# A change to a kernel

A Trainium2 kernel in raw Bass. Each change is traced through the code before it is run; then its result is given, and at the end why.

## The inputs

From the reference program:

~~~python
D_MODEL = 1024
BATCH = 1
SEQ = 256
DEPTH = 2
N_EVEN = (DEPTH + 1) // 2
N_ODD = DEPTH // 2
A_HEADS = 8
A_HEAD_DIM = 64
A_WIDTH = A_HEADS * A_HEAD_DIM
MOBA_BLOCK = 256
MOBA_TOPK = 3
Q_CHUNK = 64
ROPE_THETA = 10000.0
B_HEADS = 8
B_HEAD_K = 32
B_HEAD_V = 64
B_KEY_WIDTH = B_HEADS * B_HEAD_K
B_VAL_WIDTH = B_HEADS * B_HEAD_V
GLA_GATE_RANK = 16
GLA_GATE_NORM = 16.0
GLA_CHUNK = 64
MIX_WIDTH = A_WIDTH + B_VAL_WIDTH
EVEN_PROJ = 3 * A_WIDTH + 2 * B_KEY_WIDTH + B_VAL_WIDTH + GLA_GATE_RANK + B_VAL_WIDTH
EVEN_SPLITS = (
    A_WIDTH,
    2 * A_WIDTH,
    3 * A_WIDTH,
    3 * A_WIDTH + B_KEY_WIDTH,
    3 * A_WIDTH + 2 * B_KEY_WIDTH,
    3 * A_WIDTH + 2 * B_KEY_WIDTH + B_VAL_WIDTH,
    3 * A_WIDTH + 2 * B_KEY_WIDTH + B_VAL_WIDTH + GLA_GATE_RANK,
)
D_RNN = D_MODEL
RG_BLOCKS = 4
RG_BLOCK_W = D_RNN // RG_BLOCKS
RG_CONV = 4
LRU_C = 8.0
D_FF = 3 * D_MODEL
FFN_CONV = 3
NORM_EPS = 1e-6
NEG_INF = -1e30
_first_inputs = first_inputs
CHUNK = 64
def setup_inputs(seed=0):
    out = dict(first_inputs(seed))
    for name, value in second_inputs(seed + 1).items():
        if name != "x":
            out[name + "_2"] = value
    return out
def setup_inputs(seed=0):
    import zlib
    import numpy as np
    out = dict(_drawn_inputs(seed))
    spreads = {}
    factors = {'ffn_norm_g': 4.688,
     'od_b_a': 200.0,
     'od_b_x': 200.0,
     'ffn1_pre_2': 3.134,
     'ffn1_post_2': 4.589,
     'b_gate_2': 35.186,
     'b_pool_group_2': 8.0,
     'pool_scale_2': 10.591,
     'ffn2_pre_2': 3.468,
     'ffn2_post_2': 5.11,
     'od_conv_b': 49.92,
     'od_w_a': 39.024,
     'od_w_x': 24.424,
     'od_lambda': 35.2,
     'mix_post_2': 2.769,
     'od_w_in': 8.0,
     'od_conv_w': 8.0,
     'od_w_out': 8.0}
    for name, (base, spread) in spreads.items():
        noise = np.random.default_rng([zlib.crc32(name.encode()), seed]).standard_normal(out[name].shape)
        drawn = base * np.exp(spread * noise) if base else spread * noise
        out[name] = __import__('jax').numpy.asarray(drawn.astype(out[name].dtype))
    for name, factor in factors.items():
        out[name] = (out[name] * factor).astype(out[name].dtype)
    return out
~~~

## The kernel

This version passes the check below. Parts that the changes do not touch are left out, as marked.

~~~python
from contextlib import ExitStack
import numpy as np
import concourse.bass as bass
from concourse import mybir
from concourse.alu_op_type import AluOpType as ALU
F32 = mybir.dt.float32
F32R = mybir.dt.float32r
U32 = mybir.dt.uint32
ACT = mybir.ActivationFunctionType
AX_X = mybir.AxisListType.X
P = 128
T = 256
D = 1024
KT = D // P
EPS = 1e-6
HEADS = 8
FF1 = 3072 // P
FF2 = 2816 // P
# ... lines 19 to 24 stand in the diff
AWAKE = 6
MEAN_AT = 4
WIDE = ("upA", "upB")
FIRST = [("ev_in", 13, 13), ("ev_out", 4, 4), ("up0", FF1, FF1), ("down0", 12, 7),
         ("od_xr", 4, 4), ("od_gate0", 1, 1), ("od_ax", 2, 0), ("od_gate", 3, 3), ("od_out", 4, 4),
         ("up1", FF1, FF1), ("down1", 12, 7)]
LAYER = [("upA", FF2, 2 * FF2 - NARROW), ("downA", 12, 7), ("bg", 4, 4), ("pool_in", 4, 4), ("cv", 8, 8),
         ("gates", 8, 8), ("conv_out", 4, 4), ("pool", 1, 4), ("pool_out", 4, 4),
         ("w_o", 4, 4), ("upB", FF2, 2 * FF2 - NARROW), ("downB", 12, 7)]
C0, E0 = {}, {}
_c = _e = 0
for _name, _nc, _ne in FIRST:
    C0[_name], E0[_name] = _c, _e
    _c, _e = _c + _nc, _e + _ne
FIRST_CHUNKS = _c
for _name, _nc, _ne in LAYER:
    C0[_name], E0[_name] = _c, _e
    _c, _e = _c + _nc, _e + _ne
LAYER_CHUNKS = _c - FIRST_CHUNKS
LAYER_EVENTS = sum(n for _, _, n in LAYER)
BANKS = 4
SPLIT, AXBANKS = 5, (4, 5, 6, 7)
OUT_STAGES = ["ev_out", "down0", "od_out", "down1", "downA", "w_o", "downB"]
POST_STAGES = OUT_STAGES[4:]
HALF_STAGES = ["down0", "down1", "downA", "downB"]
CHUNKS = FIRST_CHUNKS + LAYERS2 * LAYER_CHUNKS
STREAM = CHUNKS + RING
PAR1 = {}
_at = 0
for _name, _n in [("mix0", 8), ("mix1", 8), ("ffn0", 8), ("ffn1", 8), ("final", 8), ("bgk", 2),
                  ("glag", 4), ("odw", 32), ("odb", 8), ("ba", 8), ("bx", 8), ("lam", 8),
                  ("cw0", 144), ("cb0", 48), ("cw1", 144), ("cb1", 48)]:
    PAR1[_name] = _at
    _at += _n
NPAR1 = _at
PAR2 = {}
_at = 0
for _name, _n in [("nextA", 8), ("preA", 8), ("postA", 8), ("mpre", 8), ("mpost", 8), ("preB", 8),
                  ("postB", 8), ("bgate", 16), ("cw", 24), ("bp", 8), ("ps", 8)]:
    PAR2[_name] = _at
    _at += _n
NPAR2 = _at
SCR = 48
Q_, K_, V_, BQ, BK, BV, BOG, GK = 0, 4, 8, 12, 14, 16, 20, 24
WGK, COS, SIN, PERM, ROT = 25, 26, 27, 28, 30
PROB, VT, MBMASK, LVMASK = 26, 38, 42, 44
PT, OB = 0, 8
MBUF, EBUF, QD, DECAY, APART = 0, 4, 8, 12, 24
EV_TILES = (BQ, BK, GK, Q_, Q_ + 2, K_, K_ + 2, BV, BV + 2, BOG, BOG + 2, V_, V_ + 2)
EV_GK, EV_Q = 2, 3
PRE, ACC, GEL, HID, HB = 0, 8, 16, 20, 24
YA, PIN, GA, GP, PRE2, ACC2, UU, INV = 0, 8, 16, 24, 32, 38, 41, 44
WIN, DIFF = 16, 20
XC, GB, RR, II, TMP = 0, 8, 16, 24, 32
class Signal:
    def __init__(self, sem, per_layer=0, base=0):
        self.sem, self.per_layer, self.base = sem, per_layer, base
    def count(self, n, layer=0):
        return self.sem, self.base + n + layer * self.per_layer
    def one(self):
        return self.sem, 1
class Steps:
    def __init__(self, sem, names):
        self.sem, self.names, self.at = sem, names, 0
        assert len(set(names)) == len(names)
    def after(self, name, layer=0):
        n = self.names.index(name) + 1
        return self.sem, n + layer * len(self.names)
    def did(self, name):
        assert self.names[self.at % len(self.names)] == name, (self.names[self.at % len(self.names)], name)
        self.at += 1
        return self.sem, 1
class Relay:
    def __init__(self, sem, names):
        self.sem, self.names = sem, names
    def after(self, name, layer=0):
        return self.sem, self.names.index(name) + 1 + layer * len(self.names)
    def one(self):
        return self.sem, 1
class Chunk:
    def __init__(self, phase, n, layer=0):
        self.n, self.buf, self.phase, self.layer = n, n % 3, phase, layer
        self.number = C0[phase] + n + layer * LAYER_CHUNKS
        self.slot = self.number % RING
        self.wide = phase in WIDE and n >= NARROW
        self.event = E0[phase] + n + layer * LAYER_EVENTS + (n - NARROW if self.wide else 0)
        self.bank = self.event % BANKS
        self.last = self.event + 1 if self.wide else self.event
def chunks(phase, count, layer=0, done=0):
    return [Chunk(phase, n, layer) for n in range(done, count)]
def program(nc, x_in, stream, par1_in, par2_in, ev_const, mask_const, mats, inv_in, out):
    with ExitStack() as ctx:
        def sb(name, shape, dt=F32):
            return ctx.enter_context(nc.sbuf_tensor(name, shape, dt))
        def sem(name):
            return ctx.enter_context(nc.semaphore(name))
        raw = sb("w_raw", [P, RAWS, BLOCKS * P])
        w_hi = sb("w_hi", [P, RING, BLOCKS * P], F32R)
        w_lo = sb("w_lo", [P, RING, BLOCKS * P], F32R)
        x = sb("x_resid", [P, KT, T])
        xs = sb("x_split", [P, KT, 2, T], F32R)
        with nc.sbuf_tensor("h_first", [P, 16, T], F32), nc.sbuf_tensor("h_spare", [P, 32, T], F32) as spare:
            pass
        hs = sb("h_split", [P, FF1, 2, T], F32R)
        scr = sb("scratch", [P, SCR, T])
        apart = sb("squares", [P, 4, T])
        sqb = apart[:, 0:2, :]
        sqacc = sb("square_sum", [P, 2, T])
        rinv = sb("inv_rms", [P, T])
        mat = sb("matrices", [P, 3, P])
        par1 = sb("params1", [P, NPAR1])
        par2all = sb("params2", [P, LAYERS2, NPAR2])
        small = sb("small", [P, 88])
        ps = ctx.enter_context(nc.psum_tensor("psum", [P, 8, 512], F32))
        IDENT, ONES, HEADONES = mat[:, 0, :], mat[:, 1, :], mat[:, 2, :]
        eps = small[:, 0:1]
        RINV = ps[:, 6, 0:T]
        STAT = ps[:, 7, 0:2]
        MEAN, MEAN_NEXT = ps[:, 4, 0:T], ps[:, 6, 0:T]
        RMS, UNRMS = apart[:, 2, :], apart[:, 3, :]
        eps_squared = small[:, 2:3]
        final_pre = small[:, 80:88]
        def S(a, n=1):
            return scr[:, a:a + n, :]
        def S1(a):
            return scr[:, a, :]
# ... lines 151 to 156 stand in the diff
        pair_taken = sem("psum_pair_taken")
# ... lines 158 to 164 stand in the diff
        halved = sem("post_gains_halved")
        def round_chunk(act, n):
            if n < CHUNKS:
                act.wait_ge(landed[n % RAWS], n // RAWS * 16 + 16)
                act.activation(w_hi[:, n % RING, :], raw[:, n % RAWS, :], ACT.Copy).then_inc(hi_ready, 1)
        def refill_hi(act, c):
            round_chunk(act, c.number + RING)
        def rest_chunk(dve, n):
            if n < CHUNKS:
                dve.wait_ge(hi_ready, n + 1)
                dve.tensor_tensor(w_lo[:, n % RING, :], raw[:, n % RAWS, :], w_hi[:, n % RING, :].bitcast(F32),
                                  ALU.subtract).then_inc(lo_ready, 1)
        def refill_lo(dve, c):
            rest_chunk(dve, c.number + RING - 1)
        def tile(bank_, m):
            return ps[:, bank_, m * T:(m + 1) * T]
        def multiply(pe, c, tiles_, src, k0, nk, first, last, ready=None, blk0=0, signal=None, hooks={}):
            for k in range(nk):
                if ready is not None:
                    pe.wait_ge(*ready(k0 + k))
                for m, dst in enumerate(tiles_):
                    b = (blk0 + k * 2 + m) * P
                    opens = first and k == 0 and (m == 0 or dst is not tiles_[0] and first == "apart")
                    pe.matmul(dst, w_hi[:, c.slot, b:b + P], src[:, k0 + k, 0, :], start=opens, stop=False)
                    pe.matmul(dst, w_hi[:, c.slot, b:b + P], src[:, k0 + k, 1, :], start=False, stop=False)
                    done = pe.matmul(dst, w_lo[:, c.slot, b:b + P], src[:, k0 + k, 0, :], start=False,
                                     stop=last and k == nk - 1 and m == len(tiles_) - 1)
                if k in hooks:
                    hooks[k]()
            if signal is not None:
                done.then_inc(*signal)
        def multiply_wide(pe, c, banks, src, k0, nk, first, last, ready=None, hooks={}):
            for k in range(nk):
                if ready is not None:
                    pe.wait_ge(*ready(k0 + k))
                for m, bank_ in enumerate(banks):
                    b = (k * 2 + m) * P
                    pe.matmul(ps[:, bank_, :], w_hi[:, c.slot, b:b + P],
                              src[:, k0 + k, :, :].rearrange("p a t -> p (a t)"),
                              start=first and k == 0, stop=False)
                    done = pe.matmul(tile(bank_, 0), w_lo[:, c.slot, b:b + P], src[:, k0 + k, 0, :],
                                     start=False, stop=last and k == nk - 1)
                if k in hooks:
                    hooks[k]()
            done.then_inc(chunk_done, 1)
        def pair_tiles(bank_):
            return [tile(bank_, 0), tile(bank_, 1)]
        def alternating(pe, first, second, src, nk, hi, lo, k0=0):
            both = (first, second)
            for c in both:
                pe.wait_ge(pair_taken, c.event + 1)
                pe.wait_ge(lo_ready, c.number + 1)
            for k in range(nk):
                pe.wait_ge(*hi(k0 + k))
                for c in both:
                    for m in range(2):
                        b = (k * 2 + m) * P
                        for w in (w_hi, w_lo):
                            pe.matmul(tile(c.bank, m), w[:, c.slot, b:b + P], src[:, k0 + k, 0, :],
                                      start=k == 0 and m == 0 and w is w_hi, stop=False)
            for k in range(nk):
                pe.wait_ge(*lo(k0 + k))
                for c in both:
                    for m in range(2):
                        b = (k * 2 + m) * P
                        done = pe.matmul(tile(c.bank, m), w_hi[:, c.slot, b:b + P], src[:, k0 + k, 1, :],
                                         start=False, stop=k == nk - 1 and m == 1)
                    if k == nk - 1:
                        done.then_inc(chunk_done, 1)
        def bank(pair, tiles=2):
            return ps[:, pair, 0:tiles * T].rearrange("p (m t) -> p m t", m=tiles)
# ... lines 236 to 262 left out
        def mean_pe(pe, tr, summed, l):
            pe.wait_ge(*summed)
            pe.matmul(MEAN_NEXT, ONES, tr["total"], start=True, stop=True).then_inc(*tr["stat"].one())
# ... lines 266 to 304 left out
        def split_hi(act, tr, gain, k):
            act.activation(xs[:, bass.ds(k, 1), 0, :], x[:, bass.ds(k, 1), :], ACT.Copy,
                           scale=gain[:, bass.ds(k, 1)]).then_inc(*tr["hi"].one())
        def split_lo(dve, tr, gain, k, l):
            dve.wait_ge(*tr["hi"].count(k + 1, l))
            dve.scalar_tensor_tensor(out=xs[:, bass.ds(k, 1), 1, :], in0=x[:, bass.ds(k, 1), :],
                                     scalar=gain[:, bass.ds(k, 1)],
                                     in1=xs[:, bass.ds(k, 1), 0, :].bitcast(F32),
                                     op0=ALU.mult, op1=ALU.subtract).then_inc(*tr["lo"].one())
        def pre_pe(pe, phases, tr, summed, l, mean=lambda: None, mean_at=0):
            for ph, n in phases:
                done = 0
                if ph == phases[0][0]:
# ... lines 318 to 321 left out
                    pe.wait_ge(lo_ready, c.number + 1)
                    whole(pe, c, hooks={mean_at: lambda: mean_pe(pe, tr, summed, l), 2: mean})
                    done = 3
                whole_pe(pe, ph, n, l, done)
        def whole_pe(pe, ph, n, l, done=0):
            for c in chunks(ph, n, l, done):
                pe.wait_ge(pair_taken, c.last + 1)
                pe.wait_ge(lo_ready, c.number + 1)
                whole(pe, c)
        def whole(pe, c, hooks={}):
            if c.wide:
                multiply_wide(pe, c, (c.bank, c.bank + 1), xs, 0, KT, True, True, hooks=hooks)
            else:
                multiply(pe, c, pair_tiles(c.bank), xs, 0, KT, True, True, signal=(chunk_done, 1), hooks=hooks)
# ... lines 336 to 425 left out
        def out_pe(pe, phase, per, src, nk, hi, lo, l, k0=0, tr=None, post=None, done=2):
            if per == 1 and done == 2:
                alternating(pe, Chunk(phase, 0, l), Chunk(phase, 1, l), src, nk, hi, lo, k0)
            for g, cs, pair, event in groups(phase, per, l):
                if per == 1 and g < done:
                    continue
                if per > 1 and g < 3:
                    pe.wait_ge(pair_taken, event + 2)
                    for q, c in enumerate(cs):
                        pe.wait_ge(lo_ready, c.number + 1)
# ... lines 436 to 441 left out
                for q, c in enumerate(cs):
                    pe.wait_ge(lo_ready, c.number + 1)
# ... lines 444 to 448 left out
        def tile_by_tile(pe, c, both, src, k0, nk, first, ready, tr, post, l, have=0):
            for m, dst in enumerate(both):
                for k in range(have, nk):
                    pe.wait_ge(*ready(k0 + k))
                    b = (k * 2 + m) * P
                    pe.matmul(dst, w_hi[:, c.slot, b:b + P], src[:, k0 + k, 0, :],
                              start=bool(first) and k == 0, stop=False)
                    pe.matmul(dst, w_hi[:, c.slot, b:b + P], src[:, k0 + k, 1, :], start=False, stop=False)
                    done = pe.matmul(dst, w_lo[:, c.slot, b:b + P], src[:, k0 + k, 0, :], start=False,
# ... lines 458 to 590 left out
        def up_act(act, phase, n, tr, func, conv, pre, l, final=None):
# ... lines 592 to 596 left out
            def hi(c, prev):
                s = (c.slot - prev) % RING
                act.wait_ge(*tr["hidden"].count(c.n + 1 - prev, l))
                act.activation(hs[:, bass.ds(c.n - prev, 1), 0, :], S(HID + s), ACT.Copy)\
# ... lines 601 to 609 left out
            for c in chunks(phase, n, l):
                at = c.n
                act.wait_ge(chunk_done, c.number + 1)
                if c.wide:
                    act.activation(S(ACC + 2 * c.slot, 2), ps[:, c.bank:c.bank + 2, T:2 * T], ACT.Copy)\
# ... lines 615 to 642 left out
        def up_dve(dve, phase, n, tr, conv, pre, l, post=None):
# ... lines 644 to 648 left out
            def lo(c, prev):
                s = (c.slot - prev) % RING
                dve.wait_ge(*tr["hi"].count(c.n + 1 - prev, l))
                dve.tensor_tensor(hs[:, bass.ds(c.n - prev, 1), 1, :], S(HID + s),
                                  hs[:, bass.ds(c.n - prev, 1), 0, :].bitcast(F32), ALU.subtract)\
# ... lines 654 to 700 left out
        def up_pool(pool, phase, n, tr, l):
# ... lines 702 to 707 left out
            def lo(c, prev):
                s = (c.slot - prev) % RING
                pool.wait_ge(*tr["hi"].count(c.n + 1 - prev, l))
                pool.tensor_tensor(hs[:, bass.ds(c.n - prev, 1), 1, :], S(HID + s),
                                   hs[:, bass.ds(c.n - prev, 1), 0, :].bitcast(F32), ALU.subtract)\
# ... lines 713 to 731 left out
        N = {n: pre_tracks(n, n in ("normA", "normM", "normB")) for n in
             ("mixnorm0", "ffnnorm0", "mixnorm1", "ffnnorm1", "normA", "normM", "normB")}
# ... lines 734 to 749 left out
        start_dve = Steps(sem("start_dve"), ["eps"] + [f"acc{g}" for g in range(1, 4)] + ["fold"])
# ... lines 751 to 879 left out
        def attention_pe(pe):
# ... lines 881 to 932 left out
            pe.wait_ge(lo_ready, c.number + 1)
# ... lines 934 to 937 left out
        def attended_pe(pe, g, k0, nk):
            c = Chunk("ev_out", g)
            pe.wait_ge(pair_taken, c.event + 1)
            pe.wait_ge(lo_ready, c.number + 1)
            multiply(pe, c, pair_tiles(c.bank), hs, k0, nk, k0 == 0, False, blk0=2 * k0)
        def attended_tile_pe(pe, c, m, dst):
            for k in range(4):
                b = (k * 2 + m) * P
                pe.matmul(dst, w_hi[:, c.slot, b:b + P], hs[:, k, 0, :], start=k == 0, stop=False)
                pe.matmul(dst, w_hi[:, c.slot, b:b + P], hs[:, k, 1, :], start=False, stop=False)
                pe.matmul(dst, w_lo[:, c.slot, b:b + P], hs[:, k, 0, :], start=False, stop=False)
# ... lines 949 to 992 left out
        def attention_act(act):
# ... lines 994 to 996 left out
            for t, half_ in enumerate("ab"):
                act.wait_ge(*ev_pe.after(f"lv7{half_}"))
                for b in range(2):
                    ins = act.activation(decay[0:64, 4 * t:4 * t + 4, 2 * b * P + 64:2 * b * P + P],
                                         level(t, b)[0:64, :].rearrange("p (h x) -> p h x", h=4), ACT.Copy)
# ... lines 1002 to 1007 left out
            for t, half_ in enumerate("ab"):
                act.wait_ge(*ev_pe.after(f"lv8{half_}"))
                act.activation(decay[:, 4 * t:4 * t + 4, P:2 * P], ps[:, 4 + t, :].rearrange("p (h t) -> p h t", h=4),
                               ACT.Copy).then_inc(*ev_act.did(f"sel8{half_}"))
            act.activation(S(BOG, 4), S(BOG, 4), ACT.Silu).then_inc(*ev_act.did("silu"))
            act.wait_ge(*ev_pe.after("bvT"))
            act.activation(apart[:, :, :].rearrange("p (a b) t -> p a (b t)", a=2), ps[:, 6:8, :], ACT.Copy)\
               .then_inc(*ev_act.did("bvt"))
            act.wait_ge(*ev_pe.after("vT"))
            act.activation(vt, ps[:, 6:8, :], ACT.Copy).then_inc(*ev_act.did("vt"))
            pt = S(PT, 12).rearrange("p a t -> p (a t)").rearrange("p (h c) -> p h c", h=HEADS)
            act.wait_ge(*ev_pe.after("pTa"))
            act.activation(pt[:, 0:4, :], ps[:, 0:4, 0:3 * P], ACT.Copy).then_inc(*ev_act.did("pt"))
            act.activation(small[:, 6:7], eps, ACT.Sqrt)
            act.wait_ge(*ev_pe.after("pv"))
            act.activation(hs[:, 0:4, 0, :], ps[:, 0:4, 0:T], ACT.Copy).then_inc(*ev_act.did("ohi"))
# ... lines 1024 to 1028 left out
            act.activation(hs[:, 4:8, 0, :], S(OB, 4), ACT.Copy).then_inc(*ev_act.did("ghi"))
        def odd_act(act):
# ... lines 1031 to 1041 left out
            def xr_high(g):
                act.wait_ge(*od_dve.after(f"b3_{g}"))
                act.activation(hs[:, 8 + 2 * g:10 + 2 * g, 0, :], S(XC + 2 * g, 2), ACT.Copy)\
# ... lines 1045 to 1058 left out
            def high(h):
                act.wait_ge(*od_dve.after(f"y{h}"))
                act.activation(hs[:, 2 * h:2 * h + 2, 0, :], S(GB + 2 * h, 2), ACT.Copy)\
# ... lines 1062 to 1115 left out
        def hybrid_act(act, l):
            def pooled_hi(g):
                act.wait_ge(*pool_diff.count(g + 1, l))
                act.activation(hs[:, 8 + 2 * g:10 + 2 * g, 0, :], S(DIFF, 2), ACT.Copy)\
# ... lines 1120 to 1132 left out
            def hi(c, prev):
                s = (c.n - prev) % 3
                act.wait_ge(*cv["z"].count(c.n + 1 - prev, l))
                act.activation(hs[:, bass.ds(c.n - prev, 1), 0, :], S(ACC2 + s), ACT.Copy)\
                   .then_inc(*cv["hi"].one())
            def tap2(c, prev):
                s = (c.n - prev) % 3
                act.wait_ge(*cv["u"].count(c.n + 1 - prev, l))
                act.activation(S1(ACC2 + s), S1(UU + s), ACT.Copy,
# ... lines 1142 to 1170 left out
            for g in G4:
# ... lines 1172 to 1176 left out
                act.activation(hs[:, 16 + 2 * g:18 + 2 * g, 0, :], S(PRE2 + 2 * pair, 2), ACT.Copy)\
                   .then_inc(*PL["hi"].one())
            for g in G4:
# ... lines 1180 to 1183 left out
                act.activation(hs[:, 2 * g:2 * g + 2, 0, :], S(YA + 2 * g, 2), ACT.Copy)\
# ... lines 1185 to 1245 left out
        def boundary(dve, i):
# ... lines 1247 to 1252 left out
            dve.tensor_tensor(E[:, :, 0, :], F[:, :, 0, n - 1:n].to_broadcast([P, T // n, n]), F[:, :, 0, :],
                              ALU.subtract).then_inc(*V.did(f"al{i}"))
# ... lines 1255 to 1317 left out
        def attention_dve(dve):
# ... lines 1319 to 1340 left out
            dve.tensor_tensor(hs[:, 0:4, 1, :], ps[:, 0:4, 0:T], hs[:, 0:4, 0, :].bitcast(F32), ALU.subtract)\
# ... lines 1342 to 1349 left out
            rest_chunk(dve, C0["ev_out"] + 3)
# ... lines 1351 to 1359 left out
            dve.tensor_tensor(hs[:, 4:8, 1, :], S(OB, 4), hs[:, 4:8, 0, :].bitcast(F32), ALU.subtract)\
               .then_inc(*V.did("glo"))
        def odd_dve(dve):
# ... lines 1363 to 1379 left out
            def xr_low(g):
                dve.wait_ge(*od_act.after(f"hi{g}"))
                dve.tensor_tensor(hs[:, 8 + 2 * g:10 + 2 * g, 1, :], S(XC + 2 * g, 2),
                                  hs[:, 8 + 2 * g:10 + 2 * g, 0, :].bitcast(F32), ALU.subtract)\
# ... lines 1384 to 1438 left out
            def lo(h):
                dve.wait_ge(*od_act.after(f"yhi{h}"))
                dve.tensor_tensor(hs[:, 2 * h:2 * h + 2, 1, :], S(GB + 2 * h, 2),
                                  hs[:, 2 * h:2 * h + 2, 0, :].bitcast(F32), ALU.subtract)\
# ... lines 1443 to 1458 left out
        def pool_means(pool, l):
            for g in G4:
# ... lines 1461 to 1465 left out
                pool.tensor_tensor(S(DIFF, 2), S(DIFF, 2), pair, ALU.subtract).then_inc(*pool_diff.one())
        def hybrid_dve(dve, l):
            def pooled_lo(g):
                dve.wait_ge(*pool_act.after(f"phi{g}", l))
                dve.tensor_tensor(hs[:, 8 + 2 * g:10 + 2 * g, 1, :], S(DIFF, 2),
                                  hs[:, 8 + 2 * g:10 + 2 * g, 0, :].bitcast(F32), ALU.subtract)\
# ... lines 1472 to 1512 left out
                dve.tensor_tensor(S(ACC2 + s), S(ACC2 + s), scr[:, bass.ds(n + YA, 1), :], ALU.mult)\
                   .then_inc(*cv["z"].one())
            def lo(c, prev):
                s = (c.n - prev) % 3
                dve.wait_ge(*cv["hi"].count(c.n + 1 - prev, l))
                dve.tensor_tensor(hs[:, bass.ds(c.n - prev, 1), 1, :], S(ACC2 + s),
                                  hs[:, bass.ds(c.n - prev, 1), 0, :].bitcast(F32), ALU.subtract)\
                   .then_inc(*cv["lo"].one())
            for known in range(8):
                c = Chunk("cv", known, l)
                if known == 1:
                    pooled_lo(3)
                take_scaled(dve, c, S(PRE2 + 2 * c.buf, 2))
                refill_lo(dve, c)
                dve.wait_ge(*taken(c.event))
                dve.tensor_tensor(S1(UU + c.buf), S1(PRE2 + 2 * c.buf), S1(PRE2 + 2 * c.buf + 1), ALU.mult)\
                   .then_inc(*cv["u"].one())
                if known >= 1:
                    conv(c, 1)
                if known >= 2:
                    lo(c, 2)
            conv(c, 0)
            lo(c, 1)
            lo(c, 0)
            for n in range(8):
                c = Chunk("gates", n, l)
                take_scaled(dve, c, S(PRE2 + 2 * c.buf, 2))
                refill_lo(dve, c)
            for g in G4:
                c = Chunk("conv_out", g, l)
                dve.wait_ge(chunk_done, c.number + 1)
                if g == 0:
                    dve.wait_ge(*gate_sig.count(16, l))
                dve.tensor_tensor(S(YA + 2 * g, 2), bank(c.bank), S(GA + 2 * g, 2), ALU.mult)\
                   .then_inc(pair_taken, 1)
                refill_lo(dve, c)
            c = Chunk("pool", 0, l)
            for g in G4:
                pair = g % 3
                if g == 3:
                    dve.wait_ge(chunk_done, c.number + 1)
                else:
                    dve.wait_ge(*pool_step.count(g + 1, l))
                for t in range(2):
                    k = 2 * g + t
                    ins = dve.tensor_scalar(S1(PRE2 + 2 * pair + t), tile((E0["pool"] + g + l * LAYER_EVENTS) % BANKS, t),
                                            par2all[:, l, PAR2["bp"] + k:PAR2["bp"] + k + 1],
                                            par2all[:, l, PAR2["ps"] + k:PAR2["ps"] + k + 1], ALU.add, ALU.mult)
                ins.then_inc(pair_taken, 1)
                if g == 3:
                    refill_lo(dve, c)
                dve.wait_ge(*PL["hi"].count(g + 1, l))
                dve.tensor_tensor(hs[:, 16 + 2 * g:18 + 2 * g, 1, :], S(PRE2 + 2 * pair, 2),
                                  hs[:, 16 + 2 * g:18 + 2 * g, 0, :].bitcast(F32), ALU.subtract)\
                   .then_inc(*PL["lo"].one())
            for g in G4:
                c = Chunk("pool_out", g, l)
                dve.wait_ge(chunk_done, c.number + 1)
                pre = S(PRE2 + 2 * c.buf, 2)
                dve.tensor_tensor(pre, bank(c.bank), S(GP + 2 * g, 2), ALU.mult).then_inc(pair_taken, 1)
                dve.wait_ge(*taken(c.event))
                dve.tensor_tensor(S(YA + 2 * g, 2), S(YA + 2 * g, 2), pre, ALU.add).then_inc(*PO["m"].one())
                refill_lo(dve, c)
                dve.wait_ge(*PO["hi"].count(g + 1, l))
                dve.tensor_tensor(hs[:, 2 * g:2 * g + 2, 1, :], S(YA + 2 * g, 2),
                                  hs[:, 2 * g:2 * g + 2, 0, :].bitcast(F32), ALU.subtract)\
                   .then_inc(*PO["lo"].one())
        def gains(name):
            return par1[:, PAR1[name]:PAR1[name] + KT]
        def gains2(name, l):
            return par2all[:, l, PAR2[name]:PAR2[name] + KT]
# ... lines 1584 to 1592 stand in the diff
            sp.dma_start(S(WGK, 4), ev_const).then_inc(const_landed, 16)
            sp.dma_start(S(MBMASK, 6), mask_const).then_inc(const_landed, 16)
            sp.dma_start(raw[:, 2, :], stream[2]).then_inc(landed[2], 16)
            with sp.Fori(1, CHUNKS // RAWS) as i:
                for s in range(RAWS):
                    sp.wait_ge(lo_ready, i * RAWS + (s - RAWS + 1))
                    sp.dma_start(raw[:, s, :], stream[i * RAWS + s]).then_inc(landed[s], 16)
            for n in range(CHUNKS // RAWS * RAWS, CHUNKS):
                sp.wait_ge(lo_ready, n - RAWS + 1)
                sp.dma_start(raw[:, n % RAWS, :], stream[n]).then_inc(landed[n % RAWS], 16)
            for g in range(4):
                sp.wait_ge(*last_x(2 * g + 1))
                sp.dma_start(out[:, 2 * g:2 * g + 2, :], x[:, 2 * g:2 * g + 2, :]).then_inc(out_landed, 16)
            sp.wait_ge(out_landed, 16 * 4)
        @block.gpsimd
        def _(pool):
            pool.memset(H(MBUF, 4), 0.0).then_inc(decay_zero, 1)
            pool.memset(H(DECAY, 12), 0.0).then_inc(decay_zero, 1)
            pool.memset(H(APART, 8), 0.0).then_inc(apart_zero, 1)
            pool.wait_ge(*ev_dve.after("qs"))
            pool.wait_ge(apart_zero, 1)
            for t in range(2):
                for h in range(4):
                    pool.tensor_copy(heads_apart(t)[32 * h:32 * h + 32, h, :], scr[32 * h:32 * h + 32, BQ + t, :])\
                        .then_inc(apart_ready, 1)
            pool.wait_ge(*ev_dve.after("glo"))
            pool.dma_start(S(INV, 4), inv_in).then_inc(inv_landed, 16)
            up_pool(pool, "up0", FF1, U["up0"], 0)
            up_pool(pool, "up1", FF1, U["up1"], 0)
            pool.wait_ge(inv_landed, 16)
            residual_pool(pool, PN["final"], 0, gains("final"))
            for l in range(LAYERS2):
                residual_pool(pool, PN["postA"], l)
                pool_means(pool, l)
                residual_pool(pool, PN["postM"], l)
                if l + 1 < LAYERS2:
                    residual_pool(pool, PN["postB"], l)
        @block.tensor
        def _(pe):
            pe.sem_inc(pair_taken, BANKS)
# ... lines 1633 to 1643 stand in the diff
            attention_pe(pe)
            gated_pe(pe)
            out_pe(pe, "ev_out", 1, hs, 8, None, lambda k: ev_dve.after("olo" if k < 4 else "glo"), 0, tr=O["ev_out"],
                   done=3)
            pre_pe(pe, [("up0", FF1)], N["ffnnorm0"], summed(O["ev_out"]), 0)
            out_pe(pe, "down0", 3, hs, FF1, None, hs_ready(U["up0"], 0), 0, tr=O["down0"])
            pre_pe(pe, [("od_xr", 4), ("od_gate0", 1)], N["mixnorm1"], summed(O["down0"]), 0)
            for q in range(2):
                c = Chunk("od_ax", q)
                pe.wait_ge(lo_ready, c.number + 1)
                for s in range(4):
                    j = 4 * q + s
                    if j > 3:
                        pe.wait_ge(*od_act.after(f"i{j - 4}"))
                    n = j // 2
                    multiply(pe, c, pair_tiles(AXBANKS[j % 4]), hs, 8 + 2 * n, 2, True, True,
                             lambda k, n=n: od_dve.after(f"lo{n}"), blk0=4 * s,
                             signal=(chunk_done if s == 3 else ax_done, 1))
            whole_pe(pe, "od_gate", 3, 0)
            out_pe(pe, "od_out", 1, hs, 8, lambda k: od_act.after(f"yhi{k // 2}"),
                   lambda k: od_dve.after(f"ylo{k // 2}"), 0, tr=O["od_out"])
            pre_pe(pe, [("up1", FF1)], N["ffnnorm1"], summed(O["od_out"]), 0)
            out_pe(pe, "down1", 3, hs, FF1, None, hs_ready(U["up1"], 0), 0, tr=O["down1"])
            for l in range(LAYERS2):
                if l:
                    pre_pe(pe, [("upA", FF2)], N["normA"], PN["postB"]["acc"].count(5, l - 1), l, mean_at=MEAN_AT)
                else:
                    pre_pe(pe, [("upA", FF2)], N["normA"], PN["final"]["acc"].count(5), l, lambda: final_mean(pe))
                out_pe(pe, "downA", 3, hs, FF2, None, hs_ready(U["upA"], l), l, tr=O["downA"], post=PN["postA"])
                pre_pe(pe, [("bg", 4), ("pool_in", 4), ("cv", 8), ("gates", 8)], N["normM"],
                       PN["postA"]["acc"].count(5, l), l, mean_at=MEAN_AT)
                out_pe(pe, "conv_out", 1, hs, 8, lambda k: cv["hi"].count(k + 1, l),
                       lambda k: cv["lo"].count(k + 1, l), l)
                c = Chunk("pool", 0, l)
                pe.wait_ge(lo_ready, c.number + 1)
                for g in G4:
                    event = E0["pool"] + g + l * LAYER_EVENTS
                    pe.wait_ge(pair_taken, event + 1)
                    multiply(pe, c, pair_tiles(event % BANKS), hs, 8 + 2 * g, 2, True, True,
                             lambda k, g=g: pool_dve.after(f"plo{g}", l), blk0=4 * g,
                             signal=(chunk_done, 1) if g == 3 else pool_step.one())
                out_pe(pe, "pool_out", 1, hs, 8, lambda k: PL["hi"].count((k - 16) // 2 + 1, l),
                       lambda k: PL["lo"].count((k - 16) // 2 + 1, l), l, k0=16)
                out_pe(pe, "w_o", 1, hs, 8, lambda k: PO["hi"].count(k // 2 + 1, l),
                       lambda k: PO["lo"].count(k // 2 + 1, l), l, tr=O["w_o"], post=PN["postM"])
                pre_pe(pe, [("upB", FF2)], N["normB"], PN["postM"]["acc"].count(5, l), l, mean_at=MEAN_AT)
# ... lines 1690 to 1706 stand in the diff
            for n in range(12):
                c = Chunk("ev_in", n)
                if n == 0:
                    rms_spread(act, N["mixnorm0"], 0)
                    round_chunk(act, 3)
                act.wait_ge(chunk_done, c.number + 1)
                refill_hi(act, c)
                beside_act(act, n)
            attention_act(act)
            out_act(act, "ev_out", 1, O["ev_out"], None, 0, N["ffnnorm0"], gains("ffn0"))
            cw, cb = PAR1["cw0"], PAR1["cb0"]
            up_act(act, "up0", FF1, U["up0"], ACT.Gelu_apprx_tanh,
                   (par1[:, cw:cw + 144], par1[:, cb:cb + 48]), N["ffnnorm0"], 0)
            out_act(act, "down0", 3, O["down0"], None, 0, N["mixnorm1"], gains("mix1"))
            odd_act(act)
            out_act(act, "od_out", 1, O["od_out"], None, 0, N["ffnnorm1"], gains("ffn1"))
            cw, cb = PAR1["cw1"], PAR1["cb1"]
            up_act(act, "up1", FF1, U["up1"], ACT.Gelu_apprx_tanh,
                   (par1[:, cw:cw + 144], par1[:, cb:cb + 48]), N["ffnnorm1"], 0)
            act.wait_ge(halved, 2 * LAYERS2 + 1)
            out_act(act, "down1", 3, O["down1"], None, 0, N["normA"], final_pre)
            final_act(act, PN["final"], gains("final"))
            for l in range(LAYERS2):
                more = l + 1 < LAYERS2
                up_act(act, "upA", FF2, U["upA"], ACT.Silu, None, N["normA"], l, None if l else PN["final"])
                last = out_act(act, "downA", 3, O["downA"], HB, l)
                post_act(act, PN["postA"], N["normM"], gains2("mpre", l), l, last)
                hybrid_act(act, l)
                last = out_act(act, "w_o", 1, O["w_o"], HB, l)
                post_act(act, PN["postM"], N["normB"], gains2("preB", l), l, last)
                up_act(act, "upB", FF2, U["upB"], ACT.Silu, None, N["normB"], l)
                last = out_act(act, "downB", 3, O["downB"], HB, l)
                if more:
                    post_act(act, PN["postB"], N["normA"], gains2("nextA", l), l, last)
                else:
                    rms_act(act, PN["last"], 0)
        @block.vector
        def _(dve):
# ... lines 1745 to 1763 stand in the diff
            for l in range(LAYERS2):
                for nm in ("postA", "postB"):
                    dve.tensor_scalar(gains2(nm, l), gains2(nm, l), 0.5, None, ALU.mult).then_inc(halved, 1)
            dve.tensor_tensor(final_pre, gains("final"), gains2("preA", 0), ALU.mult).then_inc(halved, 1)
            for n in range(13):
                c = Chunk("ev_in", n)
                if n == 0:
                    inverse_spread(dve, N["mixnorm0"], 0)
                    refill_lo(dve, c)
                    dve.wait_ge(*N["mixnorm0"]["stat"].after("inverse"))
                tiles_ = 1 if n == EV_GK else 2
                take_scaled(dve, c, S(EV_TILES[n], tiles_), tiles_)
                if n:
                    refill_lo(dve, c)
                beside_dve(dve, n)
            attention_dve(dve)
            out_dve(dve, "ev_out", 1, O["ev_out"], None, 0, N["ffnnorm0"], gains("ffn0"))
            cw, cb = PAR1["cw0"], PAR1["cb0"]
            up_dve(dve, "up0", FF1, U["up0"], (par1[:, cw:cw + 144], par1[:, cb:cb + 48]), N["ffnnorm0"], 0)
            out_dve(dve, "down0", 3, O["down0"], None, 0, N["mixnorm1"], gains("mix1"))
            odd_dve(dve)
            out_dve(dve, "od_out", 1, O["od_out"], None, 0, N["ffnnorm1"], gains("ffn1"))
            cw, cb = PAR1["cw1"], PAR1["cb1"]
            up_dve(dve, "up1", FF1, U["up1"], (par1[:, cw:cw + 144], par1[:, cb:cb + 48]), N["ffnnorm1"], 0)
            dve.wait_ge(halved, 2 * LAYERS2 + 1)
            out_dve(dve, "down1", 3, O["down1"], None, 0, N["normA"], final_pre)
            final_dve(dve, PN["final"], N["normA"])
            for l in range(LAYERS2):
                more = l + 1 < LAYERS2
                up_dve(dve, "upA", FF2, U["upA"], None, N["normA"], l, (PN["postB"], l - 1) if l else (PN["final"], 0))
                last = out_dve(dve, "downA", 3, O["downA"], HB, l)
                post_dve(dve, PN["postA"], gains2("postA", l), N["normM"], gains2("mpre", l), l, l, last,
                         resid_before("postA", l))
                hybrid_dve(dve, l)
                last = out_dve(dve, "w_o", 1, O["w_o"], HB, l)
                post_dve(dve, PN["postM"], gains2("mpost", l), N["normB"], gains2("preB", l), l, l, last,
                         resid_before("postM", l))
                up_dve(dve, "upB", FF2, U["upB"], None, N["normB"], l, (PN["postM"], l))
                last = out_dve(dve, "downB", 3, O["downB"], HB, l)
                if more:
                    post_dve(dve, PN["postB"], gains2("postB", l), N["normA"], gains2("nextA", l), l, l + 1, last,
                             resid_before("postB", l))
                else:
                    last_dve(dve, gains2("postB", l), resid_before("postB", l))
def blocks_of(w, ks, cols):
    a = np.stack([w[k * P:(k + 1) * P, c * P:(c + 1) * P] for k in ks for c in cols])
    return a.transpose(1, 0, 2).reshape(P, -1)
def pack_stream(i):
    s = np.zeros((STREAM, P, BLOCKS * P), np.float32)
    at = [0]
    def put(a):
        s[at[0], :, :a.shape[1]] = a
        at[0] += 1
    def pairs(w, cols, groups=(range(KT),)):
        for c in cols:
            for ks in groups:
                put(blocks_of(w, ks, c))
    two = [(2 * g, 2 * g + 1) for g in range(4)]
    w = i["ev_w_in"][0]
    low = np.zeros((D, 2 * P), np.float32)
    low[:, :16] = w[:, 2560:2576]
    w = np.concatenate([w[:, :2560], w[:, 2576:]], axis=1)
    pairs(w, [(12, 13), (14, 15)])
    pairs(low, [(0, 1)])
    pairs(w, [(2 * g, 2 * g + 1) for g in (0, 1, 2, 3, 8, 9, 10, 11, 4, 5)])
    pairs(i["ev_w_out"][0], two)
    def ffn1(l):
        pairs(i["ffn_w_up"][l], [(n, FF1 + n) for n in range(FF1)])
        pairs(i["ffn_w_down"][l], two, (range(0, 8), range(8, 16), range(16, 24)))
    ffn1(0)
# ... lines 1834 to 1915 left out
def kernel(**inputs):
# ... lines 1917 to 1921 left out
    arrays = {
        "x_in": np.ascontiguousarray(i["x"][0].T.reshape(KT, P, T).transpose(1, 0, 2)),
# ... lines 1924 to 1934 left out
~~~

## The check

Each version is built for the chip and then run in the instruction-level simulator with its race detector on. The run must end, and the outputs must be finite and agree with the reference within bounds. A version can fail by a data race, a semaphore race, a deadlock, NaN or inf, wrong values, a read of memory that it has not written, or a refusal by the build. The simulator fills memory that was never written with NaN and refuses most reads of bytes that still belong to an earlier tile.

## Change 1, to the kernel above

~~~diff
--- before.py
+++ after.py
@@ -19,6 +19,7 @@
 BLOCKS = 16
 RING = 4
 RAWS = 3
+HALF = BLOCKS * P // 2
 LAYERS2 = 2
 LEVELS = 8
 NARROW = 5
@@ -151,6 +152,9 @@
         def H(a, n=1):
             return spare[:, a:a + n, :]
         landed = [sem(f"chunk_landed_{s}") for s in range(RAWS)]
+        first_landed = sem("first_half_chunk_landed")
+        first_hi = sem("first_half_chunk_hi")
+        first_lo = sem("first_half_chunk_lo")
         hi_ready = sem("chunk_hi_ready")
         lo_ready = sem("chunk_lo_ready")
         chunk_done = sem("chunk_multiplied")
@@ -158,7 +162,7 @@
         up_scaled = sem("up_pair_scaled")
         up_right = sem("up_right_halves_copied")
         const_landed = sem("const_landed")
-        x_landed = sem("x_landed")
+        x_landed = [sem(f"x_landed_{h}") for h in range(2)]
         par_landed = sem("params1_landed")
         out_landed = sem("out_landed")
         inv_landed = sem("inv_landed")
@@ -1584,9 +1588,11 @@
         block = ctx.enter_context(nc.Block())
         @block.sync
         def _(sp):
-            sp.dma_start(raw[:, 0, :], stream[0]).then_inc(landed[0], 16)
-            sp.dma_start(x[:, :, :], x_in).then_inc(x_landed, 16)
             sp.dma_start(par1[:, :], par1_in).then_inc(par_landed, 16)
+            sp.dma_start(raw[:, 0, 0:HALF], stream[0][:, 0:HALF]).then_inc(first_landed, 16)
+            for h in range(2):
+                sp.dma_start(x[:, 4 * h:4 * h + 4, :], x_in[:, 4 * h:4 * h + 4, :]).then_inc(x_landed[h], 16)
+            sp.dma_start(raw[:, 0, HALF:], stream[0][:, HALF:]).then_inc(landed[0], 16)
             sp.dma_start(raw[:, 1, :], stream[1]).then_inc(landed[1], 16)
             sp.dma_start(mat[:, :, :], mats).then_inc(const_landed, 16)
             sp.dma_start(par2all[:, :, :], par2_in).then_inc(const_landed, 16)
@@ -1633,11 +1639,12 @@
             for n in range(13):
                 c = Chunk("ev_in", n)
                 pe.wait_ge(pair_taken, c.event + 1)
-                pe.wait_ge(lo_ready, c.number + 1)
+                pe.wait_ge(*((lo_ready, n + 1) if n else (first_lo, 1)))
                 multiply(pe, c, [tile(c.bank, 0)] if n == EV_GK else pair_tiles(c.bank), xs, 0, KT, True, True,
                          (lambda k: N["mixnorm0"]["lo"].count(k + 1)) if n == 0 else None,
                          signal=(chunk_done, 1),
-                         hooks={3: lambda: mean_pe(pe, N["mixnorm0"], start_dve.after("fold"), 0)} if n == 1 else {})
+                         hooks={3: (lambda: mean_pe(pe, N["mixnorm0"], start_dve.after("fold"), 0)) if n == 1 else
+                                (lambda: pe.wait_ge(lo_ready, 1))} if n < 2 else {})
                 if n == 0:
                     pe.wait_ge(const_landed, 16 * 4)
                 beside_pe(pe, n)
@@ -1690,17 +1697,20 @@
                 out_pe(pe, "downB", 3, hs, FF2, None, hs_ready(U["upB"], l), l, tr=O["downB"], post=post_b(l))
         @block.scalar
         def _(act):
-            round_chunk(act, 0)
-            act.wait_ge(x_landed, 16)
+            act.wait_ge(first_landed, 16)
+            act.activation(w_hi[:, 0, 0:HALF], raw[:, 0, 0:HALF], ACT.Copy).then_inc(first_hi, 1)
             act.wait_ge(par_landed, 16)
             for k in range(KT):
+                act.wait_ge(x_landed[k // 4], 16)
                 split_hi(act, N["mixnorm0"], gains("mix0"), k)
+            act.wait_ge(landed[0], 16)
+            act.activation(w_hi[:, 0, HALF:], raw[:, 0, HALF:], ACT.Copy).then_inc(hi_ready, 1)
             for g in G4:
                 if g > 1:
                     act.wait_ge(*start_dve.after(f"acc{g - 1}"))
                 act.activation((sqb if g else sqacc)[:, :, :], x[:, 2 * g:2 * g + 2, :], ACT.Square)\
                    .then_inc(*start_act.did(f"sq{g}"))
-                if g == 1:
+                if g == 0:
                     round_chunk(act, 1)
             act.wait_ge(*start_dve.after("eps"))
             round_chunk(act, 2)
@@ -1745,19 +1755,23 @@
             dve.memset(small[:, 1:2], 1.0)
             dve.memset(small[:, 2:3], EPS * EPS)
             dve.memset(small[:, 0:1], EPS).then_inc(*start_dve.did("eps"))
-            rest_chunk(dve, 0)
-            dve.wait_ge(x_landed, 16)
+            dve.wait_ge(first_hi, 1)
+            dve.tensor_tensor(w_lo[:, 0, 0:HALF], raw[:, 0, 0:HALF], w_hi[:, 0, 0:HALF].bitcast(F32), ALU.subtract)\
+               .then_inc(first_lo, 1)
             dve.wait_ge(par_landed, 16)
             for k in range(KT):
+                dve.wait_ge(x_landed[k // 4], 16)
                 split_lo(dve, N["mixnorm0"], gains("mix0"), k, 0)
+            dve.wait_ge(hi_ready, 1)
+            dve.tensor_tensor(w_lo[:, 0, HALF:], raw[:, 0, HALF:], w_hi[:, 0, HALF:].bitcast(F32), ALU.subtract)\
+               .then_inc(lo_ready, 1)
+            rest_chunk(dve, 1)
             for g in range(1, 4):
                 dve.wait_ge(*start_act.after(f"sq{g}"))
                 if g > 1:
                     dve.wait_ge(*start_dve.after(f"acc{g - 1}"))
                 dve.tensor_tensor(sqacc[:, :, :], sqacc[:, :, :], sqb[:, :, :], ALU.add)\
                    .then_inc(*start_dve.did(f"acc{g}"))
-                if g == 2:
-                    rest_chunk(dve, 1)
             fold_dve(dve, sqacc, start_dve.after("acc3"), start_dve.did("fold"))
             rest_chunk(dve, 2)
             dve.wait_ge(const_landed, 16 * 4)
~~~

### Trace

1. The diff, hunk by hunk.
- `HALF = BLOCKS * P // 2` = 16*128/2 = 1024 columns.
- Three new semaphores: `first_landed`, `first_hi`, `first_lo`.
- `x_landed` becomes a list of two semaphores.
- SP: `par1` goes first, then columns 0:1024 of chunk 0 into `raw` slot 0, x in halves of four k-tiles, columns 1024:2048 of chunk 0 on `landed[0]`, then chunk 1 as before.
- PE: for `n == 0` the opening wait is `first_lo >= 1`, and a hook at k = 3 waits `lo_ready >= 1`.
- Act: chunk 0 is rounded in two halves, the second after the eight `split_hi`. `round_chunk(act, 1)` moves from g = 1 to g = 0.
- DVE: chunk 0's rest is made in two halves, the second after the eight `split_lo`. `rest_chunk(dve, 1)` moves ahead of the accumulate loop.

2. Shapes and operands. `raw[:, 0, 0:HALF]` and `stream[0][:, 0:HALF]` are both [128, 1024]. The `HALF:` slices are [128, 1024] as well, so every column of slot 0 is written. x and `x_in` are cut as 4h:4h+4, giving 0:4 and 4:8, which are all KT = 8 tiles. `w_hi` is F32R and is still written by an Act Copy. The subtraction reads it through `.bitcast(F32)`, as `rest_chunk` does, with both SBUF inputs starting at partition 0. No SBUF is added. Four more semaphores are taken out of the 256 on the core, of which some are reserved; the full count lies in left-out lines.

3. Does the split fall where PE crosses from one half to the other? In `multiply`, `b = (blk0 + k * 2 + m) * P` with blk0 = 0. At k = 0, m = 0 it reads 0:128. At k = 3, m = 1, b = 7*128 = 896, so it reads 896:1024. At k = 4, m = 0, b = 1024. The hook test `if k in hooks` stands after the matmuls of k = 3 and before those of k = 4, so the wait on `lo_ready` falls exactly between the halves. At k = 7, m = 1 it reads 1920:2048, covered by the same wait.

4. Are `w_hi` columns 0:1024 ready at `first_lo >= 1`? DVE waits `first_hi >= 1` before the subtraction that raises `first_lo`, and Act raises `first_hi` on the Copy itself after `first_landed >= 16`. The chain DMA, Act, DVE, PE is complete. For the second half the chain is `landed[0] >= 16`, `hi_ready` = 1, `lo_ready` = 1.

5. The conditional expression in the hooks parses as `{3: (mean) if n == 1 else (wait)} if n < 2 else {}`. So n = 0 gets the wait, n = 1 gets `mean_pe`, and n = 2 to 12 get none. The lambdas run inside the same trip, so late binding of n does not arise. For n = 1 the opening wait is `lo_ready >= 2`, and for n = 12 it is `lo_ready >= 13`, unchanged from before.

6. Semaphore counts. Could `landed[0]` be raised by two DMAs in flight together? The second half of chunk 0 takes it to 16. Chunk 3 takes it to 32, issued under `i = 1, s = 0`: `lo_ready >= 1*3 + (0-3+1)` = 1. That value follows the DVE op that followed Act's wait on `landed[0] >= 16`, so the two DMAs cannot overlap. `round_chunk(3)` waits 3//3*16+16 = 32, which agrees. The first half has its own `first_landed`, and each x half has its own semaphore, so no partial count can be met by another DMA. `const_landed` still gets four DMAs: mats, par2, ev_const and masks, against `16 * 4`.

7. May chunk 3 overwrite raw slot 0 while its first half is still being read? `lo_ready = 1` is raised by the second DVE subtraction. The first subtraction is earlier on DVE, which the Trainium skill calls strict FIFO. Between the two stand the `split_lo` ops, and the Act Copy of the second half follows `split_hi`s. Is there a completion edge as well? PE consumes `first_lo`, but SP does not. What SP relies on is DVE and Act each finishing their own instructions in order. The skill's per-op flush, under which the next DVE op does not start until the pipe empties, supports that for DVE's reads. Act's first-half read finished before `first_hi`, on which DVE waited. The old read is therefore over before SP issues.

8. Order of `hi_ready` and `lo_ready`. Act: second half of chunk 0 (1), sq0, `round_chunk(1)` (2), sq1, sq2, sq3, `round_chunk(2)` (3), then `round_chunk(3)` (4) at n = 0. DVE: second half (1), `rest_chunk(1)` waiting `hi_ready >= 2` (2), accumulates, fold, `rest_chunk(2)` (3), then `refill_lo` for n = 0 is `rest_chunk(3)` (4). Each counter has one engine raising it, in chunk order.

9. Does moving chunk 1's work ahead make a cycle? DVE at `rest_chunk(1)` needs Act's `round_chunk(1)`, which needs only `landed[1]` and follows sq0. The sq0 step has no accumulate wait, as `if g > 1` shows. Act at g = 2 needs acc1, and DVE reaches acc1 after `rest_chunk(1)` and sq1, both issued before that Act wait. At g = 3 Act needs acc2, which needs sq2. The "eps" step is first on DVE. PE at n = 1, k = 3 waits fold, and nothing before fold on DVE or Act waits for PE. No cycle appears.

10. x and par1. Act and DVE both wait `x_landed[k // 4]`: k = 0 to 3 on half 0, k = 4 to 7 on half 1, matching the DMA cuts. DVE also waits `hi` count k+1. The squares read x 2g:2g+2 on Act after it has waited for both halves. `gains("mix0")` is read after `par_landed >= 16` on both engines. PE's `src[:, k, 1, :]` is guarded by `lo.count(k + 1)`, which implies hi.

11. Squares buffers: sq1 writes `sqb` before any reader, sq2 waits acc1, and acc1 waits sq1, which follows sq0's write of `sqacc`. The removed `rest_chunk(1)` at g = 2 carried only the `hi_ready >= 2` wait, which no accumulate needs.

12. Weighing: no certain or possible fault was found. The riskiest access is PE's read of the second half of slot 0 from k = 4, closed by `(lambda: pe.wait_ge(lo_ready, 1))` at k = 3. Next is chunk 3's DMA into raw slot 0, closed by `lo_ready >= 1` coming from the second subtraction. The forecast is that the version passes; the remaining risk lies in the semaphore total and in any left-out use of `x_landed`.

Verdict before the run: it passes the check (chance of passing: 93 in 100).

### Result

The version passed the check. It also gave the right result on a Trainium2 chip.

## Why change 1 passed

A near version failed with a semaphore race:

~~~text
SemaphoreRace: Activation (I-15282) waits for semaphore $113 x_landed >= 16, which can be met by SP (I-54) (incremented it to 16) and also by SP (I-55) (incremented it to 32): on hardware the wait may pass after either.
~~~

From that version to this one:

~~~diff
--- before.py
+++ after.py
@@ -163,5 +163,5 @@
         up_right = sem("up_right_halves_copied")
         const_landed = sem("const_landed")
-        x_landed = sem("x_landed")
+        x_landed = [sem(f"x_landed_{h}") for h in range(2)]
         par_landed = sem("params1_landed")
         out_landed = sem("out_landed")
@@ -1591,6 +1591,6 @@
             sp.dma_start(par1[:, :], par1_in).then_inc(par_landed, 16)
             sp.dma_start(raw[:, 0, 0:HALF], stream[0][:, 0:HALF]).then_inc(first_landed, 16)
-            for k in (0, 4):
-                sp.dma_start(x[:, k:k + 4, :], x_in[:, k:k + 4, :]).then_inc(x_landed, 16)
+            for h in range(2):
+                sp.dma_start(x[:, 4 * h:4 * h + 4, :], x_in[:, 4 * h:4 * h + 4, :]).then_inc(x_landed[h], 16)
             sp.dma_start(raw[:, 0, HALF:], stream[0][:, HALF:]).then_inc(landed[0], 16)
             sp.dma_start(raw[:, 1, :], stream[1]).then_inc(landed[1], 16)
@@ -1702,5 +1702,5 @@
             act.wait_ge(par_landed, 16)
             for k in range(KT):
-                act.wait_ge(x_landed, 16 if k < 4 else 32)
+                act.wait_ge(x_landed[k // 4], 16)
                 split_hi(act, N["mixnorm0"], gains("mix0"), k)
             act.wait_ge(landed[0], 16)
@@ -1711,5 +1711,5 @@
                 act.activation((sqb if g else sqacc)[:, :, :], x[:, 2 * g:2 * g + 2, :], ACT.Square)\
                    .then_inc(*start_act.did(f"sq{g}"))
-                if g == 1:
+                if g == 0:
                     round_chunk(act, 1)
             act.wait_ge(*start_dve.after("eps"))
@@ -1761,9 +1761,10 @@
             dve.wait_ge(par_landed, 16)
             for k in range(KT):
-                dve.wait_ge(x_landed, 16 if k < 4 else 32)
+                dve.wait_ge(x_landed[k // 4], 16)
                 split_lo(dve, N["mixnorm0"], gains("mix0"), k, 0)
             dve.wait_ge(hi_ready, 1)
             dve.tensor_tensor(w_lo[:, 0, HALF:], raw[:, 0, HALF:], w_hi[:, 0, HALF:].bitcast(F32), ALU.subtract)\
                .then_inc(lo_ready, 1)
+            rest_chunk(dve, 1)
             for g in range(1, 4):
                 dve.wait_ge(*start_act.after(f"sq{g}"))
@@ -1772,6 +1773,4 @@
                 dve.tensor_tensor(sqacc[:, :, :], sqacc[:, :, :], sqb[:, :, :], ALU.add)\
                    .then_inc(*start_dve.did(f"acc{g}"))
-                if g == 2:
-                    rest_chunk(dve, 1)
             fold_dve(dve, sqacc, start_dve.after("acc3"), start_dve.did("fold"))
             rest_chunk(dve, 2)
~~~

The place where this could most easily have broken is the split load of x. Two DMAs now carry it, both issued by SP with nothing between them, and Act and DVE must know which half has landed. The passing version gives each half its own semaphore: `x_landed = [sem(f"x_landed_{h}") for h in range(2)]`, each raised once by 16, with `act.wait_ge(x_landed[k // 4], 16)` and the same wait on DVE. For k = 0 to 3 only half 0's DMA can meet the wait; for k = 4 to 7 only half 1's.

The near version raised one `x_landed` from both DMAs and waited `16 if k < 4 else 32`. Its message names that pair: the wait for 16 "can be met by SP (I-54)" and "also by SP (I-55)". The rule is in the message, and the Trainium skill's DMA page gives the chip's reason: a DMA's 16 increments come from engines that finish independently, so with two DMAs in flight on one semaphore the count can fill from both before the first has wholly landed.

The near version also had chunk 1's rounding and rest later; its message does not concern those lines. Chunk 0's two halves follow the same rule, with `first_landed` and `landed[0]`.

The trace in hindsight. Step 6 decided it: "each x half has its own semaphore, so no partial count can be met by another DMA". Its counts recount correctly: `landed[0]` reaches 16, then 32, and chunk 3's DMA waits `lo_ready >= 1`. Step 3's columns (896:1024 at k = 3, m = 1; 1024 at k = 4) and step 8's order also hold.

Step 7 overstates one support: the skill page says that its flush is no data-visibility fence and that a next op which is not held starts earlier, and the DVE ops here all start at partition 0, so by that page's model none of them is held. What carries step 7 is DVE's in-order queue, with `lo_ready` raised by the second subtraction. Step 2 left the semaphore total to lines left out, and step 12 left any unseen use of `x_landed`; the passing build and run settle both.

To carry over. When one load is split into several DMAs that may be in flight together, check for each wait for a part that every increment of its semaphore which the wait does not count is ordered after that wait or after the increments it counts.
